# A change to a kernel

A Trainium2 kernel in raw Bass. Each change is traced through the code before it is run; then its result is given, and at the end why.

## The inputs

From the reference program:

~~~python
D_MODEL = 1024
BATCH = 1
SEQ = 256
DEPTH = 1
N_META = 16
EPS = 1e-6
BLOCK = 128
D_RNN = D_MODEL
RG_BLOCKS = 8
RG_BS = D_RNN // RG_BLOCKS
CONV_W = 4
RG_C = 8.0
MLA_HEADS = 16
Q_LORA = 384
KV_LORA = 256
QK_NOPE = 64
QK_ROPE = 32
V_DIM = 64
ROPE_BASE = 10000.0
PEER_HEADS = 8
PEER_NKEYS = 128
PEER_EXPERTS = PEER_NKEYS * PEER_NKEYS
PEER_QDIM = 256
PEER_TOPK = 16
IN_SIZES = (D_RNN, D_RNN, Q_LORA, KV_LORA, QK_ROPE, D_MODEL, D_MODEL)
IN_SPLITS = tuple(int(s) for s in np.cumsum(IN_SIZES)[:-1])
D_IN = int(sum(IN_SIZES))
DEPTH_2 = 2
N_A_LAYERS = DEPTH_2 // 2
N_B_LAYERS = DEPTH_2 - N_A_LAYERS
HEAD_DIM = 64
SB_HEADS = D_MODEL // HEAD_DIM
SWA_Q_HEADS = D_MODEL // HEAD_DIM
SWA_KV_HEADS = 4
SWA_GROUP = SWA_Q_HEADS // SWA_KV_HEADS
WINDOW = 128
Q_BLOCK = 128
D_FF = 2816
ROPE_THETA = 10000.0
RMS_EPS = 1e-6
FFN_RES_SCALE = 0.5
_drawn_inputs = setup_inputs
def setup_inputs(seed=0):
    out = dict(first_inputs(seed))
    for name, value in second_inputs(seed + 1).items():
        if name != "x":
            out[name + "_2"] = value
    return out
def setup_inputs(seed=0):
    import zlib
    import numpy as np
    out = dict(_drawn_inputs(seed))
    spreads = {}
    factors = {'norm1_g': 3.878,
     'rg_ba': 8.0,
     'rg_bx': 7.241,
     'q_norm_g': 7.607,
     'kv_norm_g': 7.747,
     'final_g': 4.714,
     'ffn1_norm_2': 4.788,
     'mix_norm_2': 3.901,
     'ffn2_norm_2': 5.967,
     'kv_norm_2': 8.0,
     'swa_sinks_2': 53.056,
     'final_norm_2': 8.289}
    for name, (base, spread) in spreads.items():
        noise = np.random.default_rng([zlib.crc32(name.encode()), seed]).standard_normal(out[name].shape)
        drawn = base * np.exp(spread * noise) if base else spread * noise
        out[name] = __import__('jax').numpy.asarray(drawn.astype(out[name].dtype))
    for name, factor in factors.items():
        out[name] = (out[name] * factor).astype(out[name].dtype)
    return out
~~~

## The kernel

This version passes the check below. Parts that the changes do not touch are left out, as marked.

~~~python
import numpy as np
import concourse.bass as bass
from concourse import mybir
from contextlib import ExitStack
F32 = mybir.dt.float32
F32R = mybir.dt.float32r
U32 = mybir.dt.uint32
ALU = mybir.AluOpType
ACT = mybir.ActivationFunctionType
AX = mybir.AxisListType
P = 128
D = 1024
C = D // P
S = 256
META = 16
T = S + META
# ... lines 17 to 20 left out
FF = 2816
NF = FF // P
FH = NF // 2
PH, NKEY, TOPK = 8, 128, 16
TAB = 1281
RAW = 4
# ... lines 27 to 31 left out
def ring_order():
# ... lines 33 to 41 left out
    first, width, pair, res, count, order, part, pairs_of = {}, {}, {}, {}, {}, [], {}, {}
    for name, blocks, cols, pairs in stages:
        first[name], width[name], pair[name], res[name], count[name] = b, cols, r, n, blocks
        order.append(name)
        part[name], pairs_of[name] = m, pairs
# ... lines 47 to 50 left out
    return first, width, pair, res, count, order, part, pairs_of
FIRST, WIDTH, PAIR, RES, BLOCKS, ORDER, PART, PAIRS_OF = ring_order()
END = FIRST[ORDER[-1]] + BLOCKS[ORDER[-1]]
NORMS = [("n1", C), ("cq", QL // P), ("ckv", KVL // P), ("n2", C), ("final1", 0), ("f0", C), ("mix0", C),
         ("f1", C), ("kv", C), ("f2", C), ("mix1", C), ("f3", C), ("final2", 0)]
# ... lines 56 to 61 stand in the diff
NV = sum(n for _, n in VECS)
class Chain:
    def __init__(self, eng, sem):
        self.eng, self.sem, self.n, self.off = eng, sem, 0, 0
    def link(self, ins):
        self.n += 1
        ins.then_inc(self.sem, 1)
        self.eng.wait_ge(self.sem, self.n + self.off)
    def loop(self, count, per, body):
        start = self.n
        with self.eng.Fori(0, count) as i:
            self.off = i * per
            body(i)
        self.off = 0
        assert self.n - start == per, (self.n - start, per)
        self.n = start + per * count
def program(nc, w, out, stop):
    ctx = ExitStack()
    with ctx:
        def sb(name, cols, dt=F32):
            return ctx.enter_context(nc.sbuf_tensor(name, [P, cols], dt))
        def sem(name):
            return ctx.enter_context(nc.semaphore(name))
# ... lines 85 to 87 left out
        xn_hi, xn_lo = sb("xn_hi", C * T, F32R), sb("xn_lo", C * T, F32R)
        op_hi, op_lo = sb("op_hi", 24 * S, F32R), sb("op_lo", 24 * S, F32R)
        h_all = sb("h_all", C * T)
        arena = sb("arena", 11520)
        half = sb("half", C * S)
        tmp = sb("tmp", 1088)
        acc = [sb(f"acc{i}", T) for i in range(2)]
# ... lines 95 to 98 left out
        vecs = sb("vecs", NV)
# ... lines 100 to 102 left out
        bank = [ctx.enter_context(nc.psum_tensor(f"bank{i}", [P, 512], F32)) for i in range(8)]
        def chunks(t, n, width, at=0):
            return t[:, at:at + n * width].rearrange("p (c t) -> p c t", t=width)
        h_t = chunks(h_all, C, T)
        hs = h_t[:, :, META:T]
        xf = [tmp[:, 0:T], tmp[:, T:2 * T]]
        sg = [tmp[:, 544:800], tmp[:, 800:1056]]
# ... lines 110 to 135 left out
        ones, ident, tri, swap = (tables[:, TAB + P * i:TAB + P * (i + 1)] for i in range(4))
        sb_mask, swa_mask = tables[:, 0:384], tables[:, 384:769]
        cos2, sin2 = tables[:, 769:769 + S], tables[:, 769 + S:TAB]
# ... lines 139 to 149 left out
        xq = (xn[0][:, :, 0:S], xn[1][:, :, 0:S])
        qk = chunks(arena, 2 * C, S)
        sv = chunks(arena, 2, D, 4096)
# ... lines 153 to 156 left out
        k_sh, v_sh, k_raw = chunks(arena, 2, S), chunks(arena, 2, S, 512), chunks(arena, 2, S, 1024)
        q_sw, q_half = chunks(arena, C, S, 2048), chunks(arena, C, S, 4096)
        sw_p = [arena[:, 6144 + 386 * n:6530 + 386 * n] for n in range(4)]
        sw_pt = [arena[:, 7688 + 384 * n:8072 + 384 * n] for n in range(2)]
        V_AT, at = {}, 0
# ... lines 162 to 164 left out
        def vec(name, c):
            return vecs[:, V_AT[name][0] + c:V_AT[name][0] + c + 1]
# ... lines 167 to 177 left out
        landed = [sem(f"landed{s}") for s in range(RAW)]
        hi_done, lo_done = sem("hi_done"), sem("lo_done")
        even_done, odd_done = sem("even_done"), sem("odd_done")
        act_read, dve_read = sem("act_read"), sem("dve_read")
        res_done = sem("res_done")
        part_done = sem("part_done")
        h_new = sem("h_new")
        ss_in, ss_done = sem("ss_in"), sem("ss_done")
        sd_done, rs_done = sem("sd_done"), sem("rs_done")
        xf_done, xhi_done, xlo_done = sem("xf_done"), sem("xhi_done"), sem("xlo_done")
# ... lines 188 to 202 left out
        q_done, q_read, key_done = sem("q_done"), sem("q_read"), sem("key_done")
        top_max, top_exp, expert_in = sem("top_max"), sem("top_exp"), sem("expert_in")
        gathered = [sem(f"gathered{s}") for s in range(4)]
# ... lines 206 to 212 stand in the diff
        tables2_in = sem("tables2_in")
        k_half, k_rot, q_swap, q_rot = sem("k_half"), sem("k_rot"), sem("q_swap"), sem("q_rot")
        sink_in = sem("sink_in")
# ... lines 216 to 230 stand in the diff
        def _(sp):
            sp.dma_start(h_t[:, :, :], w["x_t"]).then_inc(x_in, 16)
            sp.dma_start(tables[:, 0:960], w["tables1"]).then_inc(const_in, 16)
# ... lines 234 to 236 left out
            sp.dma_start(vecs[:, :], w["vecs"]).then_inc(const_in, 16)
            def load(name):
                src, cols = w[name], WIDTH[name]
                def body(k, i):
                    b = FIRST[name] + k
                    if b >= RAW:
                        sp.wait_ge(lo_done, b - RAW + 1 + 4 * i)
                    at = src[bass.ds(k + 4 * i, 1), :, :] if not isinstance(i, int) else src[k:k + 1, :, :]
                    sp.dma_start(raw[b % RAW][:, 0:cols], at.rearrange("a p n -> (a p) n"))\
                      .then_inc(landed[b % RAW], 16)
                each(sp, BLOCKS[name], body)
            for name in ORDER[:ORDER.index(stop) + 1]:
                load(name)
                if name == "pq":
                    sp.wait_ge(h_new, RES["out1"] + C)
                    sp.dma_start(tables[:, 0:TAB], w["tables2"]).then_inc(tables2_in, 16)
            sp.wait_ge(*((h_scaled, C) if stop == "pq" else (h_scaled, 2 * C) if stop == ORDER[-1] else (h_new, RES[stop] + C)))
            sp.dma_start(out, hs).then_inc(stored, 16)
            sp.wait_ge(stored, 16)
        @block.gpsimd
        def _(pool):
            pool.memset(eps[:, :], EPS).then_inc(pads, 1)
            pool.memset(xrp[:, :, 0:3], 0.0).then_inc(pads, 1)
            for part in ckvn:
                pool.memset(part[:, :, T:TP].bitcast(F32), 0.0).then_inc(pads, 1)
# ... lines 262 to 267 left out
            pool.wait_ge(ss_in, NORM["n2"] + 1)
# ... lines 269 to 279 left out
        def _(pe):
# ... lines 281 to 289 left out
            def even_free(r, i=0):
                if r >= 2:
                    pe.wait_ge(act_read, r - 1 + 4 * i)
            def odd_free(r, i=0):
                if r >= 2:
                    pe.wait_ge(dve_read, r - 1 + 4 * i)
            def pair_stage(name, x, n=T, norm=None, after=None):
                def body(k, i):
                    b, r = FIRST[name] + k, PAIR[name] + k
                    split_ready(name, k, i)
                    for c, free, done in ((0, even_free, even_done), (1, odd_free, odd_done)):
                        free(r, i)
# ... lines 302 to 318 stand in the diff
                    split_ready(name, k, i)
                    for c in range(2):
                        n = RES[name] + 2 * k + c
                        if n >= 2:
                            pe.wait_ge(h_new, n - 1 + 8 * i)
                        for kk in range(C):
                            if k == 0 and c == 0:
                                pe.wait_ge(*ready(kk))
                            last = mm3(bank[4 + n % 2][:, 0:S], tiles(b, C * c + kk), (x[0][:, kk, :], x[1][:, kk, :]),
                                       kk == 0, kk == C - 1)
                        last.then_inc(res_done, 1)
                each(pe, BLOCKS[name], body, per=2 * RAW)
# ... lines 331 to 334 left out
            for c in range(C):
# ... lines 336 to 339 left out
                mm3(bank[2 * (r % 2)][:, 0:T], tiles(FIRST["gates"], 2 * c), x).then_inc(even_done, 1)
                odd_free(r)
                mm3(bank[2 * (r % 2) + 1][:, 0:T], tiles(FIRST["gates"], 2 * c + 1), x).then_inc(odd_done, 1)
            pair_stage("lat", xn)
            pair_stage("gr", xs, n=S, after=lambda k: (norm_sum("cq", S), norm_sum("ckv", T)) if k == 1 else None)
            for k in range(4):
                split_ready("uq", k, 0)
                for c in range(4):
                    r = PAIR["uq"] + 2 * k + c // 2
                    (odd_free if c % 2 else even_free)(r)
                    for kk in range(3):
                        if k == 0 and c == 0:
                            pe.wait_ge(xlo_done, SPLIT0["cq"] + kk + 1)
# ... lines 353 to 445 left out
            def query_part(h, n):
                c, kk = n // C, n % C
# ... lines 448 to 473 left out
            for h in range(2):
                for n in range(2 * C):
                    if h == 0 and n < C:
                        pe.wait_ge(xlo_done, SPLIT0["n2"] + n + 1)
# ... lines 478 to 506 left out
            last.then_inc(y_back, 1)
            pe.wait_ge(peer_h, C)
            norm_sum("final1", S)
# ... lines 510 to 517 stand in the diff
                    c, part = k // 2, k % 2
                    n = RES[name] + c
                    split_ready(name, k, i)
                    if part == 0:
                        pe.wait_ge(h_new, n - 1 + 2 * i)
                    for t in range(FH):
                        kk = FH * part + t
                        if k < 2:
                            pe.wait_ge(in_lo, NF * f + kk + 1)
                        last = mm3(bank[4 + n % 2][:, 0:S], tiles(FIRST[name] + k, t),
                                   (inner[0][:, kk, :], inner[1][:, kk, :]), kk == 0, kk == NF - 1)
                    last.then_inc(res_done if part else part_done, 1)
                each(pe, BLOCKS[f"ffo{f}"], down, per=2 * RAW)
            def values_stage(name, blocks, width, per):
                parts = width // 512 or 1
                cols = min(width, 512)
                for k in range(blocks):
                    split_ready(name, k, 0)
                    b = FIRST[name] + k
                    for t in range(2):
                        for hf in range(parts):
# ... lines 539 to 541 left out
                            for kk in range(per):
                                ci = per * k + kk
                                at = width * kk + 512 * hf
                                last = mm3(bank[2 * (r % 2) + c][:, 0:cols],
                                           (xq[0][:, ci, P * t:P * t + P], xq[1][:, ci, P * t:P * t + P]),
                                           (w_hi[b % 2][:, at:at + cols], w_lo[b % 2][:, at:at + cols]),
                                           ci == 0, ci == C - 1)
                            if k == blocks - 1:
                                last.then_inc(odd_done if c else even_done, 1)
                    if k < blocks - 1:
                        last.then_inc(part_done, 1)
# ... lines 553 to 563 stand in the diff
                if h >= 4:
                    pe.wait_ge(z_mask, h - 3)
                rows_ = slice(base, base + 64)
                nc.tensor.matmul(four[h % 4][:, 0:S], qk[rows_, C + c, 0:P], qk[rows_, c, :], start=True, stop=True)
                nc.tensor.matmul(four[h % 4][:, S:S + P], qk[rows_, C + c, P:S], qk[rows_, c, P:S],
# ... lines 569 to 594 left out
            sb_values(H - 2)
            sb_values(H - 1)
            residual_stage("sbo", o2, lambda kk: (sbo_lo, kk + 1))
# ... lines 598 to 608 stand in the diff
                if k >= 2:
                    pe.wait_ge(q_rot, k - 1)
                for c in range(2):
                    last = nc.tensor.matmul(bank[4 + k % 2][:, S * c:S * c + S], swap, q_sw[:, 2 * k + c, :],
                                            start=True, stop=True)
                last.then_inc(q_swap, 1)
            pair_stage("sq", xq, n=S, norm="mix1", after=lambda k: swap_halves_of(k - 1) if k else None)
# ... lines 616 to 656 left out
        def _(act):
            chain = Chain(act, act_step)
            def round_block(b, cols, i=0):
                act.wait_ge(landed[b % RAW], 16 * (b // RAW + 1) + 16 * i)
                nc.scalar.activation(w_hi[b % 2][:, 0:cols], raw[b % RAW][:, 0:cols], ACT.Copy).then_inc(hi_done, 1)
            def done_of(name, k, i=0):
# ... lines 663 to 671 left out
                per = max(1, PAIRS_OF[name] // BLOCKS[name])
# ... lines 673 to 675 left out
            def round_next(name, k, i=0):
                b = FIRST[name] + k + 1
                if b >= END or (name == stop and k == BLOCKS[name] - 1 and isinstance(i, int)):
                    return
                nxt = name if k + 1 < BLOCKS[name] else ORDER[ORDER.index(name) + 1]
                if k >= 1 or not isinstance(i, int):
                    act.wait_ge(*done_of(name, k - 1, i))
                elif b >= 2:
                    prev = ORDER[ORDER.index(name) - 1]
                    act.wait_ge(*done_of(prev, BLOCKS[prev] - 1))
                round_block(b, WIDTH[nxt], i)
# ... lines 687 to 719 stand in the diff
                    copy(dst[0][:, c, 0:n], xf[c % 2][:, 0:n]).then_inc(xhi_done, 1)
            act.wait_ge(const_in, 80)
            act.wait_ge(pads, 1)
            lam = vecs[:, V_AT["lam"][0]:V_AT["lam"][0] + C]
            chain.link(nc.scalar.activation(lam_t[:, 0:C], lam, ACT.Abs))
            nc.scalar.activation(lam_t[:, 0:C], lam_t[:, 0:C], ACT.Exp, scale=-1.0).then_inc(lam_e, 1)
            round_block(0, TILE)
            norm_hi("n1", T, xn)
            def xr(k, i, ps):
                if k == 0:
                    act.wait_ge(pads, 2)
                copy(xrp[:, 2 * k, 3:3 + T], ps[:, 0:T]).then_inc(act_read, 1)
            def conv_parts(k):
                for c in (2 * k, 2 * k + 1):
                    act.wait_ge(conv_done, c + 1)
                    copy(conv[0][:, c, :], xc[:, c, :]).then_inc(conv_hi, 1)
# ... lines 736 to 739 left out
            for c in range(C):
                r = PAIR["gates"] + c
                act.wait_ge(even_done, r + 1)
                nc.scalar.activation(r_t[:, c, :], bank[2 * (r % 2)][:, 0:T], ACT.Sigmoid, bias=vec("ba", c))\
                  .then_inc(act_read, 1)
            act.wait_ge(dve_read, PAIR["lat"])
            nc.scalar.activation(i_t[:, :, :], i_t[:, :, :], ACT.Sigmoid).then_inc(lru_act, 1)
            def lat(k, i, ps):
                dst = (ckvf[:, 0, :], kr_raw, cqf[:, 1, :])[k]
                src = ps[:, 0:T] if k < 2 else ps[:, META:T]
                copy(dst, src).then_inc(act_read, 1)
# ... lines 751 to 864 left out
            def coefficient(n, s, i):
# ... lines 866 to 875 left out
                nc.scalar.activation(diag[s % 2], ident, ACT.Copy, scale=coef[:, 4 + s % 4:5 + s % 4]).then_inc(diag_done, 1)
            round_next("pq", 0)
            take_queries(0)
            for t in range(2):
                act.wait_ge(xt_ps, t + 1)
                copy(x_tok[:, t, 0:512], bank[4 + 2 * t][:, :]).then_inc(xt_read, 1)
# ... lines 882 to 884 left out
            for n in range(2 * PH):
# ... lines 886 to 901 left out
                if n > 0:
                    chain.loop(2, 8, lambda i: [coefficient(n, 8 + s, i) for s in range(4)])
                if n % 2 and n // 2 + 2 < PH:
                    round_next("pq", n // 2 + 2)
            for t in range(2):
                act.wait_ge(row_used, 16 * (2 * PH - 1 + t))
                copy(y_tok[:, t, 0:512], bank[4 + 2 * t][:, :]).then_inc(y_tok_act, 1)
# ... lines 909 to 938 stand in the diff
                chain.link(nc.scalar.activation(a, a, ACT.Exp))
                nc.scalar.activation(a, a, ACT.Ln, bias=1.0).then_inc(soft_in, 1)
# ... lines 941 to 947 left out
            def sb_take(m, i):
                act.wait_ge(sbo_done, 2 * m + 2 + 4 * i)
                copy(part(op_hi, S * m, S, i, 2 * S), bank[m % 2][:, 0:S]).then_inc(sbo_hi, 1)
# ... lines 951 to 955 left out
            sb_turn(0, 0)
            chain.loop(3, 4, lambda i: sb_turn(1, i))
# ... lines 958 to 973 stand in the diff
                src = sinks[:, h:h + 1] if isinstance(i, int) else soft[:, bass.ds(25 + h + 4 * i, 1)]
                copy(four[h % 4][:, P:P + 1], src).then_inc(sink_in, 1)
# ... lines 976 to 984 left out
            def sw_copy(h, i):
# ... lines 986 to 988 left out
                copy(sw_pt[h % 2], bank[6 + h % 2][:, 0:384]).then_inc(w_pt, 1)
                if h >= 2 and h % 2 == 0:
                    sw_take(h // 2 - 1, i)
            def sw_take(m, i):
                act.wait_ge(w_pv, 2 * m + 2 + 4 * i)
                copy(part(op_hi, S * m, S, i, 2 * S), bank[m % 2][:, 0:S]).then_inc(w_hi_o, 1)
# ... lines 995 to 1006 left out
            for h in range(H - 4, H):
                sw_exps(h, 0)
                if h + 2 < H:
                    sink(h + 2, 0)
# ... lines 1011 to 1018 stand in the diff
            v = nc.vector
            chain = Chain(dve, dve_step)
            link = chain.link
            def part(t, at, n, i=0, step=0):
                return t[:, at:at + n] if isinstance(i, int) else t[:, bass.ds(at + step * i, n)]
            def rest_of_block(b, cols, i=0):
                dve.wait_ge(hi_done, b + 1 + 4 * i)
                v.tensor_tensor(w_lo[b % 2][:, 0:cols], raw[b % RAW][:, 0:cols], w_hi[b % 2][:, 0:cols].bitcast(F32),
                                ALU.subtract).then_inc(lo_done, 1)
            def rest_next(name, k, i=0):
                b = FIRST[name] + k + 1
                if b >= END or (name == stop and k == BLOCKS[name] - 1 and isinstance(i, int)):
# ... lines 1031 to 1045 stand in the diff
                if c == 0:
                    ins = v.tensor_tensor(a, src, src, ALU.mult)
                else:
                    link(v.tensor_tensor(xf[0][:, 0:n], src, src, ALU.mult))
                    ins = v.tensor_tensor(a, a, xf[0][:, 0:n], ALU.add)
                if c == count - 1:
# ... lines 1052 to 1066 stand in the diff
                    v.tensor_tensor(dst[1][:, c, 0:n], whole(c), dst[0][:, c, 0:n].bitcast(F32), ALU.subtract)\
                     .then_inc(xlo_done, 1)
                for c in range(count):
# ... lines 1070 to 1077 stand in the diff
            def residual_stage(name, norm, scale=1.0):
# ... lines 1079 to 1108 stand in the diff
            link(v.tensor_scalar(z2, e, 2.0, None, ALU.add))
            link(v.reciprocal(z2, z2))
            link(v.tensor_tensor(z, z2, e, ALU.mult))
# ... lines 1112 to 1125 left out
            def xr(k, i, ps):
                v.tensor_copy(xrp[:, 2 * k + 1, 3:3 + T], ps[:, 0:T]).then_inc(dve_read, 1)
            def convolve(k):
                dve.wait_ge(act_read, PAIR["xr"] + k + 1)
                dve.wait_ge(dve_read, PAIR["xr"] + k + 1)
                dve.wait_ge(pads, 2)
                for c in (2 * k, 2 * k + 1):
                    y = xc[:, c, :]
                    link(v.tensor_scalar(y, xrp[:, c, 0:T], vec("cw0", c), vec("cb", c), ALU.mult, ALU.add))
                    for t in (1, 2, 3):
                        ins = v.scalar_tensor_tensor(y, xrp[:, c, t:t + T], vec(f"cw{t}", c), y, ALU.mult, ALU.add)
                        ins.then_inc(conv_done, 1) if t == 3 else link(ins)
# ... lines 1138 to 1161 left out
            def recurrence(k):
# ... lines 1163 to 1173 left out
                if k == 1:
                    dve.wait_ge(lru_act, 4)
                    link(v.tensor_tensor(i_t[:, :, :], i_t[:, :, :], r_t[:, :, :], ALU.mult))
                    for c in range(C):
                        ins = v.tensor_tensor_scan(xc[:, c, :], a_t[:, c, :], i_t[:, c, :], 0.0, ALU.mult, ALU.add)
# ... lines 1179 to 1192 left out
            for g in range(H // 8):
                ins = v.tensor_copy(kh[64:96, 8 * g:8 * g + 8, :],
# ... lines 1195 to 1352 left out
            def dot(n, s, i):
                q = 16 * n + s
                i4 = 0 if isinstance(i, int) else 4 * i
                turns = q // 4 + 1
# ... lines 1357 to 1385 left out
            for t in range(2):
                dve.wait_ge(row_used, 16 * (2 * PH - 1 + t))
                v.tensor_copy(y_tok[:, t, 512:D], bank[5 + 2 * t][:, :]).then_inc(y_tok_dve, 1)
# ... lines 1389 to 1391 left out
            for c in range(C):
                hc = hs[:, c, :]
                v.tensor_tensor(hc, hc, bank[c // 2][:, S * (c % 2):S * (c % 2) + S], ALU.add).then_inc(peer_h, 1)
                dve.wait_ge(peer_h, c + 1)
                link(v.tensor_tensor(xf[0][:, 0:S], hc, hc, ALU.mult))
                ins = v.tensor_tensor(a, a, xf[0][:, 0:S], ALU.add)
                ins.then_inc(ss_in, 1) if c == C - 1 else link(ins)
            def norm_in_place(name):
                j = NORM[name]
                a = acc[j % 2][:, 0:S]
                dve.wait_ge(sd_done, j + 1)
                v.reciprocal(a, a).then_inc(rs_done, 1)
                dve.wait_ge(rs_done, j + 1)
                for c in range(C):
                    v.scalar_tensor_tensor(hs[:, c, :], hs[:, c, :], vec(name, c), a, ALU.mult, ALU.mult).then_inc(h_scaled, 1)
# ... lines 1407 to 1442 stand in the diff
                dve.wait_ge(z_done, h + 1 + 4 * i)
                if h >= 4:
                    dve.wait_ge(w_done, h - 3 + 4 * i)
                link(v.scalar_tensor_tensor(zm[u], four[u][:, 0:384], SCALE, sb_mask, ALU.mult, ALU.add))
# ... lines 1447 to 1449 left out
            def exponents(h, i):
                u = h % 4
                dve.wait_ge(suf_done, h + 1 + 4 * i)
                v.tensor_tensor(zm[u], zm[u], bank[6 + u % 2][:, 0:384], ALU.subtract).then_inc(arg_done, 1)
            def softplus(h, i):
# ... lines 1455 to 1458 left out
                v.scalar_tensor_tensor(sp_t[u % 2], zm[u], 0.0, az[u % 2], ALU.max, ALU.add).then_inc(sp_done, 1)
            def sb_rest(m, i):
                dve.wait_ge(sbo_hi, m + 1 + 2 * i)
                v.tensor_tensor(part(op_lo, S * m, S, i, 2 * S), bank[m % 2][:, 0:S],
                                part(op_hi, S * m, S, i, 2 * S).bitcast(F32), ALU.subtract).then_inc(sbo_lo, 1)
# ... lines 1464 to 1478 left out
            sb_rest(H // 2 - 2, 0)
            sb_rest(H // 2 - 1, 0)
            residual_stage("sbo", "f1")
# ... lines 1482 to 1493 stand in the diff
                dve.wait_ge(k_half, 4)
                both = lambda x: x.unsqueeze(1).to_broadcast([P, 2, S])
                link(v.tensor_tensor(k_sh[:, :, :], k_sh[:, :, :], both(sin2), ALU.mult))
                link(v.tensor_tensor(k_raw[:, :, :], k_raw[:, :, :], both(cos2), ALU.mult))
# ... lines 1498 to 1505 stand in the diff
                swapped = bank[4 + k % 2].rearrange("p (c t) -> p c t", t=S)
                link(v.tensor_tensor(t, swapped, both(sin2), ALU.mult))
                link(v.tensor_tensor(q, q, both(cos2), ALU.mult))
                v.tensor_tensor(q, q, t, ALU.add).then_inc(q_rot, 1)
            def sq_in(k, i, ps):
# ... lines 1511 to 1517 stand in the diff
                s_ = four[u][:, 0:385]
                dve.wait_ge(sink_in, h + 1 + 4 * i)
                link(v.scalar_tensor_tensor(s_, s_, SCALE, swa_mask, ALU.mult, ALU.add))
# ... lines 1521 to 1532 left out
            def sw_rest(m, i):
                dve.wait_ge(w_hi_o, m + 1 + 2 * i)
                v.tensor_tensor(part(op_lo, S * m, S, i, 2 * S), bank[m % 2][:, 0:S],
                                part(op_hi, S * m, S, i, 2 * S).bitcast(F32), ALU.subtract).then_inc(w_lo_o, 1)
# ... lines 1537 to 1564 left out
def arrange(a):
# ... lines 1566 to 1589 left out
    for n in range(4):
        layer, which = n // 2, n % 2 + 1
        gate, up = np.split(a[f"ffn{which}_w_in_2"][layer], 2, axis=1)
# ... lines 1593 to 1596 left out
    w["qk"] = tiles_of(np.concatenate([q, k], axis=1), 2)
    w["sbv"] = v2.reshape(4, 2, P, D).transpose(0, 2, 1, 3).reshape(4, P, TILE)
    w["sbo"] = tiles_of(a["sb_w_o_2"][0], 2)
    kk, kv = np.split(a["kv_w_2"], 2, axis=1)
    w["kvk"] = tiles_of(kk, 2)
    w["kvv"] = rows_of(kv)[None]
    w["sq"] = tiles_of(a["swa_w_q_2"][0].reshape(D, H, 64)[:, HEAD_AT].reshape(D, D), 2)
    w["swo"] = tiles_of(a["swa_w_o_2"][0].reshape(H, 64, D)[HEAD_AT].reshape(D, D), 2)
# ... lines 1605 to 1620 left out
    before = np.where(p < p.T, f(0), no)
# ... lines 1622 to 1637 left out
~~~

## The check

Each version is built for the chip and then run in the instruction-level simulator with its race detector on. The run must end, and the outputs must be finite and agree with the reference within bounds. A version can fail by a data race, a semaphore race, a deadlock, NaN or inf, wrong values, a read of memory that it has not written, or a refusal by the build. The simulator fills memory that was never written with NaN and refuses most reads of bytes that still belong to an earlier tile.

## Change 1, to the kernel above

~~~diff
--- before.py
+++ after.py
@@ -56,6 +56,7 @@
 NORM = {name: j for j, name in enumerate([name for name, _ in NORMS if name != "f2"])}
 NORM["f2"] = NORM["kv"]
 SPLIT0 = {name: sum(c for _, c in NORMS[:j]) for j, (name, _) in enumerate(NORMS)}
+AFTER = ("f0", "mix0", "f1", "kv", "f2", "mix1", "f3")
 VECS = [("n1", C), ("cq", 3), ("ckv", 2), ("cw0", C), ("cw1", C), ("cw2", C), ("cw3", C), ("cb", C), ("ba", C),
         ("bx", C), ("lam", C), ("n2", C), ("final1", C), ("f0", C), ("f1", C), ("f2", C), ("f3", C), ("mix0", C),
         ("mix1", C), ("kv", C), ("final2", C)]
@@ -206,7 +207,9 @@
         dot_done, diag_done, row_used = sem("dot_done"), sem("diag_done"), sem("row_used")
         y_tok_act, y_tok_dve, y_back = sem("y_tok_act"), sem("y_tok_dve"), sem("y_back")
         peer_h, h_scaled = sem("peer_h"), sem("h_scaled")
+        gate_in, up_in = sem("gate_in"), sem("up_in")
         in_hi, in_lo = sem("in_hi"), sem("in_lo")
+        qk_scaled = sem("qk_scaled")
         z_done, z_mask, soft_in, sp_done = sem("z_done"), sem("z_mask"), sem("soft_in"), sem("sp_done")
         suf_done, arg_done, w_done, sbo_done = sem("suf_done"), sem("arg_done"), sem("w_done"), sem("sbo_done")
         sbo_hi, sbo_lo = sem("sbo_hi"), sem("sbo_lo")
@@ -216,15 +219,18 @@
         w_sc, w_mask, w_exp, w_p = sem("w_sc"), sem("w_mask"), sem("w_exp"), sem("w_p")
         w_tr, w_pt, w_pv, w_hi_o, w_lo_o = sem("w_tr"), sem("w_pt"), sem("w_pv"), sem("w_hi_o"), sem("w_lo_o")
         stored = sem("stored")
-        def each(eng, n, body, tail=0, per=RAW):
-            turns = (n - tail) // per
+        def each(eng, n, body, tail=0, per=RAW, peel=False):
+            first = min(RAW, n - tail) if peel else 0
+            for k in range(first):
+                body(k, 0)
+            turns = (n - tail - first) // per
             if turns >= 2:
                 with eng.Fori(0, turns) as i:
-                    for u in range(per):
+                    for u in range(first, first + per):
                         body(u, i * (per // RAW) if per > RAW else i)
             else:
                 turns = 0
-            for k in range(per * turns, n):
+            for k in range(first + per * turns, n):
                 body(k, 0)
         block = ctx.enter_context(nc.Block())
         @block.sync
@@ -302,17 +308,22 @@
                         o = bank[2 * (r % 2) + c][:, 0:n]
                         for kk in range(C):
                             if norm and k == 0 and c == 0:
+                                if norm in AFTER and norm != "f2" and kk == C - 1:
+                                    norm_sum(norm, S)
                                 pe.wait_ge(xlo_done, SPLIT0[norm] + kk + 1)
                             last = mm3(o, tiles(b, C * c + kk), (x[0][:, kk, :], x[1][:, kk, :]), kk == 0, kk == C - 1)
                         last.then_inc(done, 1)
                     if after:
                         after(k)
-                each(pe, BLOCKS[name], body, per=2 * RAW)
+                each(pe, BLOCKS[name], body, per=2 * RAW, peel=norm is not None)
             def norm_sum(name, n):
                 j = NORM[name]
+                a, o = acc[j % 2], bank[6 + j % 2]
                 pe.wait_ge(ss_in, j + 1)
-                nc.tensor.matmul(bank[6 + j % 2][:, 0:n], ones, acc[j % 2][:, 0:n], start=True, stop=True)\
-                  .then_inc(ss_done, 1)
+                if name in ("mix0", "kv"):
+                    for t in range(2):
+                        nc.tensor.matmul(o[:, S + t:S + t + 1], a[:, P * t:P * t + P], ones[:, 0:1], start=True, stop=True)
+                nc.tensor.matmul(o[:, 0:n], ones, a[:, 0:n], start=True, stop=True).then_inc(ss_done, 1)
             def residual_stage(name, x, ready):
                 def body(k, i):
                     b = FIRST[name] + k
@@ -510,8 +521,6 @@
             if stop == "pq":
                 return
             def swiglu(f, norm):
-                if norm != "f2":
-                    norm_sum(norm, S)
                 pair_stage(f"ffi{f}", xq, n=S, norm=norm)
                 def down(k, i):
                     name = f"ffo{f}"
@@ -553,11 +562,11 @@
             swiglu(0, "f0")
             if stop == "ffo0":
                 return
-            norm_sum("mix0", S)
             pair_stage("qk", xq, n=S, norm="mix0")
             values_stage("sbv", 4, D, 2)
             pe.wait_ge(act_read, PAIR["sbv"] + 2)
             pe.wait_ge(dve_read, PAIR["sbv"] + 2)
+            pe.wait_ge(qk_scaled, 8)
             pe.wait_ge(tables2_in, 16)
             def logits(h):
                 base, c = 64 * (h % 2), h // 2
@@ -598,11 +607,9 @@
             if stop == "sbo":
                 return
             swiglu(1, "f1")
-            norm_sum("kv", S)
             pair_stage("kvk", xq, n=S, norm="kv")
             values_stage("kvv", 1, S, C)
             swiglu(2, "f2")
-            norm_sum("mix1", S)
             def swap_halves_of(k):
                 pe.wait_ge(act_read, PAIR["sq"] + k + 1)
                 pe.wait_ge(dve_read, PAIR["sq"] + k + 1)
@@ -687,33 +694,49 @@
             def stage_start(name):
                 prev = ORDER[ORDER.index(name) - 1]
                 act.wait_ge(*done_of(prev, BLOCKS[prev] - 1))
-            def pair_stage(name, body, start=True, tail=0, before=None, after=None):
+            def pair_stage(name, body, start=True, tail=0, before=None, after=None, norm=None):
                 if start:
                     stage_start(name)
                 def step(k, i):
                     round_next(name, k, i)
                     if before:
                         before(k)
+                    if norm and k == 0:
+                        norm_root(norm)
                     r = PAIR[name] + k
                     act.wait_ge(even_done, r + 1 + 4 * i)
                     body(k, i, bank[2 * (r % 2)])
                     if after:
                         after(k)
-                each(act, BLOCKS[name], step, tail)
-            def residual_stage(name):
+                each(act, BLOCKS[name], step, tail, peel=norm is not None)
+            def residual_stage(name, norm=None):
                 stage_start(name)
-                each(act, BLOCKS[name], lambda k, i: round_next(name, k, i), 1)
+                halves = name.startswith("ffo")
+                def hi(m, i=0):
+                    act.wait_ge(xf_done, SPLIT0[norm] + m + 1 + 2 * i)
+                    copy(part(xn_hi, T * m, S, i, 2 * T), sg[m % 2]).then_inc(xhi_done, 1)
+                def step(k, i):
+                    round_next(name, k, i)
+                    if norm and k >= 1 and not (halves and k % 2):
+                        for m in (k // 2 - 1,) if halves else (2 * k - 2, 2 * k - 1):
+                            hi(m, i)
+                each(act, BLOCKS[name], step, 1, peel=norm is not None)
+                if norm:
+                    for m in (C - 1,) if halves else (C - 2, C - 1):
+                        hi(m)
             def copy(o, x):
                 return nc.scalar.activation(o, x, ACT.Copy)
-            def norm_root(name, n, size):
+            def norm_root(name, n=S, size=D):
                 j = NORM[name]
+                if name in ("mix0", "kv"):
+                    n = S + 2
                 act.wait_ge(ss_done, j + 1)
                 nc.scalar.activation(acc[j % 2][:, 0:n], bank[6 + j % 2][:, 0:n], ACT.Sqrt, bias=eps[:, :],
                                      scale=1.0 / size).then_inc(sd_done, 1)
             def part(t, at, n, i=0, step=0):
                 return t[:, at:at + n] if isinstance(i, int) else t[:, bass.ds(at + step * i, n)]
             def norm_hi(name, n, dst, size=D):
-                if name != "f2":
+                if name not in AFTER:
                     norm_root(name, n, size)
                 for c in range(dict(NORMS)[name]):
                     act.wait_ge(xf_done, SPLIT0[name] + c + 1)
@@ -909,30 +932,35 @@
             norm_root("final1", S, D)
             if stop == "pq":
                 return
-            def swiglu(f, norm, first=False):
-                norm_hi(norm, S, xq)
+            def swiglu(f, norm, following):
                 def up(k, i, ps):
                     r = PAIR[f"ffi{f}"] + k
                     act.wait_ge(dve_read, r - 1 + 4 * i)
-                    nc.scalar.activation(sg[k % 2], ps[:, 0:S], ACT.Silu).then_inc(act_read, 1)
+                    act.wait_ge(gate_in, NF * f + k + 1 + 4 * i)
+                    nc.scalar.activation(sg[k % 2], xf[k % 2][:, 0:S], ACT.Silu).then_inc(act_read, 1)
                     act.wait_ge(dve_read, r + 1 + 4 * i)
                     copy(part(op_hi, S * k, S, i, 4 * S), xf[k % 2][:, 0:S]).then_inc(in_hi, 1)
-                pair_stage(f"ffi{f}", up)
-                residual_stage(f"ffo{f}")
-            swiglu(0, "f0")
+                if norm == "f2":
+                    norm_hi(norm, S, xq)
+                pair_stage(f"ffi{f}", up, norm=norm if norm != "f2" else None)
+                residual_stage(f"ffo{f}", following)
+            norm_hi("f0", S, xq)
+            swiglu(0, "f0", "mix0")
             if stop == "ffo0":
                 return
-            norm_hi("mix0", S, xq)
             def qk_in(k, i, ps):
                 copy(part(arena, 2 * S * k, S, i, 8 * S), ps[:, 0:S]).then_inc(act_read, 1)
-            pair_stage("qk", qk_in)
+            pair_stage("qk", qk_in, norm="mix0")
             stage_start("sbv")
             for k in range(4):
                 round_next("sbv", k)
+            def over_rms(norm, o, ps, t):
+                act.wait_ge(rs_done, NORM[norm] + 1)
+                return nc.scalar.activation(o, ps, ACT.Copy, scale=acc[NORM[norm] % 2][:, S + t:S + t + 1])
             for t in range(2):
                 r = PAIR["sbv"] + t
                 act.wait_ge(even_done, r + 1)
-                copy(sv[:, t, 0:512], bank[2 * (r % 2)][:, :]).then_inc(act_read, 1)
+                over_rms("mix0", sv[:, t, 0:512], bank[2 * (r % 2)][:, :], t).then_inc(act_read, 1)
             def softplus(h, i):
                 a = az[h % 2]
                 act.wait_ge(z_mask, h + 1 + 4 * i)
@@ -958,16 +986,14 @@
             weights(H - 2, 0)
             weights(H - 1, 0)
             sb_take(H // 2 - 1, 0)
-            residual_stage("sbo")
+            residual_stage("sbo", "f1")
             if stop == "sbo":
                 return
-            swiglu(1, "f1")
-            norm_hi("kv", S, xq)
-            pair_stage("kvk", lambda k, i, ps: copy(k_raw[:, 0, :], ps[:, 0:S]).then_inc(act_read, 1))
-            pair_stage("kvv", lambda k, i, ps: copy(v_sh[:, 0, :], ps[:, 0:S]).then_inc(act_read, 1))
-            swiglu(2, "f2")
-            norm_hi("mix1", S, xq)
-            pair_stage("sq", lambda k, i, ps: copy(q_sw[:, 2 * k, :], ps[:, 0:S]).then_inc(act_read, 1))
+            swiglu(1, "f1", "kv")
+            pair_stage("kvk", lambda k, i, ps: copy(k_raw[:, 0, :], ps[:, 0:S]).then_inc(act_read, 1), norm="kv")
+            pair_stage("kvv", lambda k, i, ps: over_rms("kv", v_sh[:, 0, :], ps[:, 0:S], 0).then_inc(act_read, 1))
+            swiglu(2, "f2", "mix1")
+            pair_stage("sq", lambda k, i, ps: copy(q_sw[:, 2 * k, :], ps[:, 0:S]).then_inc(act_read, 1), norm="mix1")
             act.wait_ge(k_rot, 2)
             def sink(h, i):
                 act.wait_ge(w_sc, h + 1 + 4 * i)
@@ -1011,8 +1037,8 @@
                 sw_copy(h - 1, 0)
             sw_copy(H - 1, 0)
             sw_take(H // 2 - 1, 0)
-            residual_stage("swo")
-            swiglu(3, "f3")
+            residual_stage("swo", "f3")
+            swiglu(3, "f3", None)
             norm_root("final2", S, D)
         @block.vector
         def _(dve):
@@ -1031,15 +1057,17 @@
                     return
                 nxt = name if k + 1 < BLOCKS[name] else ORDER[ORDER.index(name) + 1]
                 rest_of_block(b, WIDTH[nxt], i)
-            def pair_stage(name, body, tail=0, after=None):
+            def pair_stage(name, body, tail=0, after=None, norm=None):
                 def step(k, i):
                     rest_next(name, k, i)
+                    if norm and k == 0:
+                        inverse_rms(norm)
                     r = PAIR[name] + k
                     dve.wait_ge(odd_done, r + 1 + 4 * i)
                     body(k, i, bank[2 * (r % 2) + 1])
                     if after:
                         after(k)
-                each(dve, BLOCKS[name], step, tail)
+                each(dve, BLOCKS[name], step, tail, peel=norm is not None)
             def square_sum(name, src, n, c, count):
                 j = NORM[name]
                 a = acc[j % 2][:, 0:n]
@@ -1052,15 +1080,19 @@
                     ins.then_inc(ss_in, 1)
                 else:
                     link(ins)
+            def inverse_rms(name, n=S):
+                j = NORM[name]
+                a = acc[j % 2][:, 0:S + 2 if name in ("mix0", "kv") else n]
+                dve.wait_ge(sd_done, j + 1)
+                v.reciprocal(a, a).then_inc(rs_done, 1)
+                dve.wait_ge(rs_done, j + 1)
             def norm_apply(name, src, n, dst, full=None):
                 def whole(c):
                     return xf[c % 2][:, 0:n] if full is None else full[:, c, :]
                 j, s0 = NORM[name], SPLIT0[name]
                 a = acc[j % 2][:, 0:n]
-                if name != "f2":
-                    dve.wait_ge(sd_done, j + 1)
-                    v.reciprocal(a, a).then_inc(rs_done, 1)
-                    dve.wait_ge(rs_done, j + 1)
+                if name not in AFTER:
+                    inverse_rms(name, n)
                 count = dict(NORMS)[name]
                 def rest(c):
                     dve.wait_ge(xhi_done, s0 + c + 1)
@@ -1070,8 +1102,11 @@
                     if c >= 2:
                         rest(c - 2)
                         dve.wait_ge(xlo_done, s0 + c - 1)
-                    v.scalar_tensor_tensor(whole(c), src[:, c, :], vec(name, c), a, ALU.mult, ALU.mult)\
-                     .then_inc(xf_done, 1)
+                    if name in AFTER:
+                        ins = v.tensor_scalar(whole(c), src[:, c, :], vec(name, c), None, ALU.mult)
+                    else:
+                        ins = v.scalar_tensor_tensor(whole(c), src[:, c, :], vec(name, c), a, ALU.mult, ALU.mult)
+                    ins.then_inc(xf_done, 1)
                 for c in range(max(0, count - 2), count):
                     rest(c)
                 dve.wait_ge(xlo_done, s0 + count)
@@ -1079,30 +1114,44 @@
                 j = NORM[norm]
                 a = acc[j % 2][:, 0:S]
                 link(v.memset(a, 0.0))
-                blocks = BLOCKS[name] // C if BLOCKS[name] > C else 1
-                per = 1 if blocks == 2 else 2
+                halves = name.startswith("ffo")
+                after = norm in AFTER
+                def chunk(m, i):
+                    n = RES[name] + m
+                    dve.wait_ge(res_done, n + 1 + 2 * i)
+                    hc = h_t[:, m, META:T] if isinstance(i, int) else h_all[:, bass.ds(T * m + META + 2 * T * i, S)]
+                    v.scalar_tensor_tensor(hc, bank[4 + n % 2][:, 0:S], scale, hc, ALU.mult, ALU.add).then_inc(h_new, 1)
+                    dve.wait_ge(h_new, n + 1 + 2 * i)
+                    if after:
+                        gain = vec(norm, m) if isinstance(i, int) else vecs[:, bass.ds(V_AT[norm][0] + m + 2 * i, 1)]
+                        v.tensor_scalar(sg[m % 2], hc, gain, None, ALU.mult).then_inc(xf_done, 1)
+                    link(v.tensor_tensor(xf[0][:, 0:S], hc, hc, ALU.mult))
+                    ins = v.tensor_tensor(a, a, xf[0][:, 0:S], ALU.add)
+                    if m == C - 1 and isinstance(i, int):
+                        ins.then_inc(ss_in, 1)
+                    else:
+                        link(ins)
+                def lo(m, i=0):
+                    dve.wait_ge(xhi_done, SPLIT0[norm] + m + 1 + 2 * i)
+                    v.tensor_tensor(part(xn_lo, T * m, S, i, 2 * T), sg[m % 2],
+                                    part(xn_hi, T * m, S, i, 2 * T).bitcast(F32), ALU.subtract).then_inc(xlo_done, 1)
+                    dve.wait_ge(xlo_done, SPLIT0[norm] + m + 1 + 2 * i)
                 def step(k, i):
                     rest_next(name, k, i)
-                    if blocks == 2 and k % 2 == 0:
-                        return
-                    for c in range(per):
-                        m = per * k + c if blocks == 1 else k // 2
-                        n = RES[name] + m
-                        dve.wait_ge(res_done, n + 1 + 2 * i)
-                        hc = h_t[:, m, META:T] if isinstance(i, int) else h_all[:, bass.ds(T * m + META + 2 * T * i, S)]
-                        v.scalar_tensor_tensor(hc, bank[4 + n % 2][:, 0:S], scale, hc, ALU.mult, ALU.add).then_inc(h_new, 1)
-                        dve.wait_ge(h_new, n + 1 + 2 * i)
-                        link(v.tensor_tensor(xf[0][:, 0:S], hc, hc, ALU.mult))
-                        ins = v.tensor_tensor(a, a, xf[0][:, 0:S], ALU.add)
-                        if m == C - 1 and isinstance(i, int):
-                            ins.then_inc(ss_in, 1)
-                        else:
-                            link(ins)
-                turns = 0 if blocks == 1 else (BLOCKS[name] - 1) // RAW
-                if turns:
-                    chain.loop(turns, 4, lambda i: [step(k, i) for k in range(RAW)])
-                for k in range(RAW * turns, BLOCKS[name]):
+                    if after and k >= 1 and not (halves and k % 2):
+                        for m in (k // 2 - 1,) if halves else (2 * k - 2, 2 * k - 1):
+                            lo(m, i)
+                    for m in () if halves and k % 2 == 0 else (k // 2,) if halves else (2 * k, 2 * k + 1):
+                        chunk(m, i)
+                if halves:
+                    for k in range(RAW):
+                        step(k, 0)
+                    chain.loop(2, 4, lambda i: [step(RAW + k, i) for k in range(RAW)])
+                for k in range(3 * RAW if halves else 0, BLOCKS[name]):
                     step(k, 0)
+                if after:
+                    for m in (C - 1,) if halves else (C - 2, C - 1):
+                        lo(m)
             dve.wait_ge(const_in, 80)
             dve.wait_ge(lam_e, 1)
             e, z, z2, q, lam = (lam_t[:, C * n:C * n + C] for n in (0, 2, 3, 4, 5))
@@ -1407,36 +1456,53 @@
             norm_in_place("final1")
             if stop == "pq":
                 return
+            dve.wait_ge(h_scaled, C)
+            norm_apply("f0", hs, S, xq)
             for c in range(C):
-                dve.wait_ge(h_scaled, c + 1)
                 square_sum("f0", hs[:, c, :], S, c, C)
             def swiglu(f, norm, following, between=None):
-                norm_apply(norm, hs, S, xq)
-                if between:
+                rms, u = acc[NORM[norm] % 2][:, 0:S], acc[(NORM[norm] + 1) % 2][:, 0:S]
+                if norm == "f2":
+                    norm_apply(norm, hs, S, xq)
                     between()
                 def up(k, i, ps):
                     r, n = PAIR[f"ffi{f}"] + k, NF * f + k
+                    dve.wait_ge(even_done, r + 1 + 4 * i)
+                    v.tensor_tensor(xf[k % 2][:, 0:S], bank[2 * (r % 2)][:, 0:S], rms, ALU.mult).then_inc(gate_in, 1)
+                    dve.wait_ge(odd_done, r + 1 + 4 * i)
+                    v.tensor_tensor(u, ps[:, 0:S], rms, ALU.mult).then_inc(up_in, 1)
+                    dve.wait_ge(up_in, n + 1 + 4 * i)
                     dve.wait_ge(act_read, r + 1 + 4 * i)
-                    v.tensor_tensor(xf[k % 2][:, 0:S], sg[k % 2], ps[:, 0:S], ALU.mult).then_inc(dve_read, 1)
+                    v.tensor_tensor(xf[k % 2][:, 0:S], sg[k % 2], u, ALU.mult).then_inc(dve_read, 1)
                     dve.wait_ge(in_hi, n + 1 + 4 * i)
                     v.tensor_tensor(part(op_lo, S * k, S, i, 4 * S), xf[k % 2][:, 0:S],
                                     part(op_hi, S * k, S, i, 4 * S).bitcast(F32), ALU.subtract).then_inc(in_lo, 1)
                     dve.wait_ge(in_lo, n + 1 + 4 * i)
-                pair_stage(f"ffi{f}", up)
+                def step(k, i):
+                    rest_next(f"ffi{f}", k, i)
+                    if k == 0 and norm != "f2":
+                        inverse_rms(norm)
+                    up(k, i, bank[2 * ((PAIR[f"ffi{f}"] + k) % 2) + 1])
+                each(dve, NF, step, peel=True)
                 residual_stage(f"ffo{f}", following, 0.5)
             swiglu(0, "f0", "mix0")
             if stop == "ffo0":
                 return
-            norm_apply("mix0", hs, S, xq)
+            inverse = acc[NORM["mix0"] % 2]
             def qk_in(k, i, ps):
-                v.tensor_scalar(part(arena, 2 * S * k + S, S, i, 8 * S), ps[:, 0:S], 1.0, None, ALU.mult).then_inc(dve_read, 1)
-            pair_stage("qk", qk_in)
+                v.tensor_tensor(part(arena, 2 * S * k + S, S, i, 8 * S), ps[:, 0:S], inverse[:, 0:S], ALU.mult)\
+                 .then_inc(dve_read, 1)
+                dve.wait_ge(act_read, PAIR["qk"] + k + 1 + 4 * i)
+                q = part(arena, 2 * S * k, S, i, 8 * S)
+                v.tensor_tensor(q, q, inverse[:, 0:S], ALU.mult).then_inc(qk_scaled, 1)
+            pair_stage("qk", qk_in, norm="mix0")
             for k in range(4):
                 rest_next("sbv", k)
             for t in range(2):
                 r = PAIR["sbv"] + t
                 dve.wait_ge(odd_done, r + 1)
-                v.tensor_copy(sv[:, t, 512:D], bank[2 * (r % 2) + 1][:, :]).then_inc(dve_read, 1)
+                v.tensor_scalar(sv[:, t, 512:D], bank[2 * (r % 2) + 1][:, :], inverse[:, S + t:S + t + 1], None, ALU.mult)\
+                 .then_inc(dve_read, 1)
             dve.wait_ge(tables2_in, 16)
             def masked_logits(h, i):
                 u = h % 4
@@ -1482,12 +1548,15 @@
             if stop == "sbo":
                 return
             swiglu(1, "f1", "kv")
-            norm_apply("kv", hs, S, xq)
-            pair_stage("kvk", lambda k, i, ps: v.tensor_copy(k_raw[:, 1, :], ps[:, 0:S]).then_inc(dve_read, 1))
-            pair_stage("kvv", lambda k, i, ps: v.tensor_copy(v_sh[:, 1, :], ps[:, 0:S]).then_inc(dve_read, 1))
+            inverse_kv = acc[NORM["kv"] % 2]
+            pair_stage("kvk", lambda k, i, ps: v.tensor_copy(k_raw[:, 1, :], ps[:, 0:S]).then_inc(dve_read, 1), norm="kv")
+            pair_stage("kvv", lambda k, i, ps: v.tensor_scalar(v_sh[:, 1, :], ps[:, 0:S], inverse_kv[:, S + 1:S + 2], None,
+                                                               ALU.mult).then_inc(dve_read, 1))
             def rotate_keys():
                 dve.wait_ge(act_read, PAIR["kvk"] + 1)
                 dve.wait_ge(dve_read, PAIR["kvk"] + 1)
+                over = inverse_kv[:, 0:S].unsqueeze(1).to_broadcast([P, 2, S])
+                link(v.tensor_tensor(k_raw[:, :, :], k_raw[:, :, :], over, ALU.mult))
                 for base in (0, 64):
                     for dst, src in ((base, base + 32), (base + 32, base)):
                         v.tensor_copy(k_sh[dst:dst + 32, :, :], k_raw[src:src + 32, :, :]).then_inc(k_half, 1)
@@ -1498,8 +1567,11 @@
                 v.tensor_tensor(k_sh[:, :, :], k_sh[:, :, :], k_raw[:, :, :], ALU.add).then_inc(k_rot, 1)
                 v.tensor_scalar(sinks, small[:, TOPK:TOPK + H], 1.0 / SCALE, None, ALU.mult).then_inc(k_rot, 1)
             swiglu(2, "f2", "mix1", rotate_keys)
-            norm_apply("mix1", hs, S, xq)
+            inverse_mix1 = acc[NORM["mix1"] % 2][:, 0:S]
             def rotate_queries(k):
+                if k == 0:
+                    link(v.tensor_tensor(sin2, sin2, inverse_mix1, ALU.mult))
+                    link(v.tensor_tensor(cos2, cos2, inverse_mix1, ALU.mult))
                 dve.wait_ge(q_swap, k + 1)
                 q, t = q_sw[:, 2 * k:2 * k + 2, :], q_half[:, 2 * k:2 * k + 2, :]
                 both = lambda x: x.unsqueeze(1).to_broadcast([P, 2, S])
@@ -1511,7 +1583,7 @@
                 v.tensor_copy(q_sw[:, 2 * k + 1, :], ps[:, 0:S]).then_inc(dve_read, 1)
                 if k:
                     rotate_queries(k - 1)
-            pair_stage("sq", sq_in)
+            pair_stage("sq", sq_in, norm="mix1")
             rotate_queries(3)
             def sw_mask(h, i):
                 u = h % 4
~~~

### Trace

1. Hunks in order.
- `AFTER` names seven norms.
- Three semaphores are added: `gate_in`, `up_in`, `qk_scaled`.
- `each` gains `peel`.
- PE: `norm_sum` moves inside `pair_stage` at kk == 7 and adds two one-column matmuls for mix0 and kv (banks 6/7, columns 256 and 257). PE also waits `qk_scaled` 8.
- ACT: `norm_root` moves into step 0. `residual_stage` gains `hi` copies from `sg` to `xn_hi`. Silu reads `xf`. `over_rms` scales values.
- DVE: `inverse_rms`; `norm_apply` without rms; `residual_stage` gains a gain multiply and `lo`; `swiglu` scales gate and up, using the other `acc` as `u`; q/k, v, keys and sin/cos are scaled.

2. `each` with peel, by hand. ffi has 22 blocks. On DVE and ACT first=4 and turns=(22-4)//4=4, so u runs 4..7 with i 0..3 and covers 4..19, then 20 and 21. On PE per=8 gives turns=2: u is 4..11 with i 0 and 2, again 4..19, then 20 and 21. ACT ffo has n=16, tail=1: first=4, turns=11//4=2, covering 4..11, then 12..15. sbo on ACT: first=min(4,3)=3, then block 3. qk (8): turns=1 becomes 0, and `range(4, 8)` runs statically. No block is lost or doubled. `split_ready` and `done_of` are partly left out; their arguments keep the form k + 4i.

3. Which `acc` belongs to whom? NORM gives f0 5, mix0 6, f1 7, kv=f2 8, mix1 9, f3 10, final2 11. In swiglu 0, rms is acc1 and `u` acc0; then `memset` clears acc0 for mix0. Swiglu 1: acc1/acc0, next kv on acc0. Swiglu 2: acc0/acc1, next mix1 on acc1. Swiglu 3: acc0/acc1, next final2 on acc1. Each `u` is dead when the sum begins, because the last product is followed by `wait_ge(in_hi, ...)`, and ACT raised that after `dve_read`. sbo clears acc1 (f0, dead); swo clears acc0, whose ACT readers in kvv precede `act_read` increments that PE and DVE wait on downstream.

4. Start of f0. DVE waits `h_scaled` C, applies the gain, and waits every xlo. It then forms squares and raises `ss_in`. PE at kk=7 waits ss_in 6. ACT leaves `norm_hi("f0")`, rounds the next block, then waits ss_done 6. DVE's `rest_next` needs only that rounding, which stands before `norm_root`, so there is no cycle. `inverse_rms` follows sd_done.

5. Does ffi reuse a PSUM bank too soon? DVE now reads even bank 2*(r%2), but PE's `even_free` waits `act_read`, not `gate_in`. Silu waits `gate_in` NF*f+k+1+4i before raising act_read, so act_read r-1 implies that DVE's read of round r-2 finished. The odd bank is guarded by dve_read, raised by a product issued after `wait_ge(up_in, ...)`. ACT touches neither bank, and PE fills the other pair meanwhile.

6. `xf` and `sg` inside `up`. Gate writes xf[k%2]; Silu reads it; DVE overwrites it only after act_read r+1; ACT copies it after dve_read r+1; DVE subtracts after in_hi and waits in_lo. The next write to that half is two rounds later. Silu's write to sg[k%2] waits dve_read r-1, the product of round r-2. At k=0 the residual's `lo` was last to read sg, and DVE waited xlo_done before issuing gate. All are ordered.

7. Residual ffo. Peel k=0..3: chunk 0 at k=1, lo(0) at k=2, chunk 1 at k=3. Loop i=0: k=4 lo(1), k=5 chunk 2, k=6 lo(2), k=7 chunk 3. i=1 shifts by two: lo 3, chunk 4, lo 4, chunk 5. Tail: 12 lo(5), 13 chunk 6, 14 lo(6), 15 chunk 7, then lo(7). Links per turn are two chunks times two, 4, matching `chain.loop(2, 4, ...)`. Chunk m+2 overwrites sg[m%2] after lo(m). ACT's hi(m) at even k needs xf_done from DVE step k-1, which needs PE block k-1, whose remainder was produced at DVE step k-2. No cycle.

8. sbo and swo have pairs of chunks per block. ACT step k copies 2k-2 and 2k-1; DVE does both lo before chunks 2k and 2k+1. PE reads `op_hi`/`op_lo` while `xn` is rewritten; the previous xn readers on PE precede res_done, and matmuls complete in program order. What the omitted lines alias to `tmp` or `xn` during attention cannot be seen; the residual follows those uses on DVE. Semaphore totals SPLIT0 + m + 1 follow the time order f0, mix0, f1, kv, f2, mix1, f3.

9. Are the extra columns right? `lhsT=a[:, P*t:P*t+P]` with `ones[:, 0:1]` yields, on partition p, the sum for token P*t+p. `values_stage` places those same tokens on partitions, so scale column S+t fits. Three starts share one bank: the Trainium skill's PSUM page says first_mm clears bits, not data, and nothing accumulates later, so columns 256 and 257 survive. acc is 272 wide; root and reciprocal cover 258. ss_done rides on the last matmul. `over_rms` waits rs_done 7 for mix0 and 9 for kv.

10. Algebra. q and k: odd chunks are scaled from PSUM, even chunks after act_read, and PE waits all eight `qk_scaled`. Keys: k_raw is multiplied once, linked, before the half copies. f2 shares kv's inverse over the same h. Queries: sin2 and cos2 are multiplied once at k==0, after the keys have used the plain tables, and swapped halves carry the same per-token factor. Silu sees a scaled gate. Splitting an unnormalised value keeps the relative error.

11. xn before f2: ACT writes xn_hi after xf_done, which DVE raises after kvv's odd_done, after PE's reads of xq. For f0, the path through norm_sum final1 and sd_done orders earlier xn uses.

12. Operands. `tensor_scalar` takes `vecs[:, bass.ds(...,1)]` as a dynamic pointer scalar inside the loop. It is [P,1] SBUF in fp32; the Trainium skill allows pointer scalars, but does not say whether the builder accepts a register-held start for one. `h_all` with `bass.ds` is already a tensor operand. Copy with a pointer scale already occurs in `diag`. Each DVE instruction takes one PSUM input at most.

13. Weighing: no fault was found in counts, banks, aliasing or algebra. The riskiest new access is DVE's read of the even bank under a guard naming act_read; `act.wait_ge(gate_in, NF * f + k + 1 + 4 * i)` closes it. The residual doubt lies in the dynamic gain scalar and the omitted helpers. The forecast is a pass.

Verdict before the run: it passes the check (chance of passing: 84 in 100).

### Result

The version passed the check.

## Why change 1 passed

A near version failed with a data race:

~~~text
RaceCondition: Single-core race (core 0)
READ(h_all) without proper synchronization with prior op WRITE(h_all) which is DVE instruction #1488, but this READ is only synchronized with DVE instructions through #1487.
[cut]
~~~

From that version to this one:

~~~diff
--- before.py
+++ after.py
@@ -221,5 +221,5 @@
         stored = sem("stored")
         def each(eng, n, body, tail=0, per=RAW, peel=False):
-            first = RAW if peel else 0
+            first = min(RAW, n - tail) if peel else 0
             for k in range(first):
                 body(k, 0)
@@ -316,5 +316,5 @@
                     if after:
                         after(k)
-                each(pe, BLOCKS[name], body, per=2 * RAW)
+                each(pe, BLOCKS[name], body, per=2 * RAW, peel=norm is not None)
             def norm_sum(name, n):
                 j = NORM[name]
@@ -1457,4 +1457,5 @@
             if stop == "pq":
                 return
+            dve.wait_ge(h_scaled, C)
             norm_apply("f0", hs, S, xq)
             for c in range(C):
~~~

The easiest place to break was the start of `f0`. The old kernel met `dve.wait_ge(h_scaled, c + 1)` before each `square_sum`, and `norm_apply("f0", hs, S, xq)` came later inside `swiglu`. The change puts `norm_apply` first, so it becomes the first reader of what `norm_in_place("final1")` wrote, and it deletes the per-chunk wait. The line that keeps this right is `dve.wait_ge(h_scaled, C)`: all 8 scaled writes of `hs` finish before the first gain multiply.

The near version lacks that line. Its message reports a READ of `h_all` against DVE write #1488, synchronised only through #1487. Likely #1487 is the reciprocal, covered by `dve.wait_ge(rs_done, j + 1)`, and #1488 is the chunk 0 write, read by the first `tensor_scalar`; the message prints neither instruction.

The rule, from the message, is that program order on DVE does not order a read after a write. The Trainium skill's VectorE page agrees: the DRAIN does not make a same-engine read-after-write safe. How this distance of instructions would behave on a chip was not run.

The other new accesses have waits too: `gate_in` guards the even bank, `up_in` guards `u`, and `qk_scaled` guards the even chunks of q and k, which are scaled in place.

The trace in hindsight. The forecast was right. Step 4 holds the deciding fact, "DVE waits `h_scaled` C", but does not say which hazard it closes. Step 13 instead ranks the even-bank read as riskiest, while the near run broke on `h_all`.

Step 6 is false for one call: "At k=0 the residual's `lo` was last to read sg". Before `swiglu(0, ...)` no residual with `lo` has run; Silu there follows `gate_in` 1. Step 2's "On DVE and ACT first=4" is false for ACT in ffi2: `norm=norm if norm != "f2" else None` gives no peel there, so 5 turns cover blocks 0..19. Its ACT count for ffo is likewise false for ffo3, whose `following` is None: without a peel, 3 turns cover 0..11. No block is lost in either. Step 1's "banks 6/7" is too wide: mix0 is 6 and kv is 8 in NORM, so both use bank 6. The other recounted loops, links, NORM indices and semaphore values hold.

Steps 2, 8 and 13 leave parts open over left-out helpers or aliasing. The pass settles these for the simulator, as well as step 12's doubt whether the build accepts the gain scalar at a `bass.ds` offset.

To carry over. When a pass over a buffer is moved ahead of the loop that carried the waits on its writer, check that the new first reader waits for every write, even when reader and writer are both on DVE.
